# A change to a kernel

A Trainium2 kernel in raw Bass. Each change is traced through the code before it is run; then its result is given, and at the end why.

## The inputs

From the reference program:

~~~python
D_MODEL = 1024
BATCH = 1
SEQ = 2048
DEPTH = 1
DEC_BATCH = 8
DEC_SEQ = 8
PAST_LEN = 4096
PAGE_SIZE = 128
HD = 64
N_ATT_HEADS = D_MODEL // 128
ATT_WIDTH = N_ATT_HEADS * HD
MLSTM_HEADS = 4
MLSTM_WIDTH = D_MODEL - ATT_WIDTH
MLSTM_HD = MLSTM_WIDTH // MLSTM_HEADS
ROT_DIM = HD // 4
ROPE_THETA = 500000.0
DILATED = ((128, 1), (512, 4), (2048, 16))
MAX_WINDOW = 2048
BLOCK = 128
CONV_W = 4
CHUNK = 128
D_FF = 4 * D_MODEL
EPS = 1e-6
IN_SIZES = (ATT_WIDTH, ATT_WIDTH, ATT_WIDTH, 2 * MLSTM_WIDTH, MLSTM_WIDTH, MLSTM_WIDTH, 2 * MLSTM_HEADS)
IN_COLS = sum(IN_SIZES)
IN_SPLITS = tuple(int(s) for s in np.cumsum(IN_SIZES)[:-1])
kernel_name = 'dilated_swa_mlstm_hybrid_step'
_drawn_inputs = setup_inputs
def setup_inputs(seed: int = 0) -> dict:
    key = jax.random.key(seed)
    ks = jax.random.split(key, 20)
    nrm = jax.random.normal
    wb = min(MAX_WINDOW, PAST_LEN)
    f_bias = jnp.linspace(3.0, 6.0, MLSTM_HEADS, dtype=jnp.float32)[None, :] + 0.1 * nrm(ks[9], (DEPTH, MLSTM_HEADS))
    i_bias = 0.1 * nrm(ks[10], (DEPTH, MLSTM_HEADS))
    return {
        'x_prompt': nrm(ks[0], (BATCH, SEQ, D_MODEL), jnp.float32),
        'x_sample': nrm(ks[1], (DEC_BATCH, DEC_SEQ, D_MODEL), jnp.float32),
        'cache_win_k': nrm(ks[2], (DEPTH, DEC_BATCH, wb, N_ATT_HEADS, HD), jnp.float32),
        'cache_win_v': nrm(ks[3], (DEPTH, DEC_BATCH, wb, N_ATT_HEADS, HD), jnp.float32),
        'state_conv': nrm(ks[4], (DEPTH, DEC_BATCH, CONV_W - 1, 2 * MLSTM_WIDTH), jnp.float32),
        'state_C': 0.2 * nrm(ks[5], (DEPTH, DEC_BATCH, MLSTM_HEADS, MLSTM_HD, MLSTM_HD), jnp.float32),
        'state_n': 0.2 * nrm(ks[6], (DEPTH, DEC_BATCH, MLSTM_HEADS, MLSTM_HD), jnp.float32),
        'state_m': jax.random.uniform(ks[7], (DEPTH, DEC_BATCH, MLSTM_HEADS), jnp.float32, 0.0, 4.0),
        'norm1_g': 1.0 + 0.01 * nrm(ks[8], (DEPTH, D_MODEL)),
        'w_in': nrm(ks[11], (DEPTH, D_MODEL, IN_COLS)) * D_MODEL ** -0.5,
        'b_gate': jnp.concatenate([i_bias, f_bias], axis=-1),
        'w_conv': nrm(ks[12], (DEPTH, CONV_W, 2 * MLSTM_WIDTH)) * CONV_W ** -0.5,
        'b_conv': 0.01 * nrm(ks[13], (DEPTH, 2 * MLSTM_WIDTH)),
        'mh_norm_g': 1.0 + 0.01 * nrm(ks[14], (DEPTH, MLSTM_WIDTH)),
        'w_out': nrm(ks[15], (DEPTH, D_MODEL, D_MODEL)) * D_MODEL ** -0.5,
        'norm2_g': 1.0 + 0.01 * nrm(ks[16], (DEPTH, D_MODEL)),
        'w_up': nrm(ks[17], (DEPTH, D_MODEL, D_FF)) * D_MODEL ** -0.5,
        'w_down': nrm(ks[18], (DEPTH, D_FF, D_MODEL)) * D_FF ** -0.5,
        'norm_f_g': 1.0 + 0.01 * nrm(ks[19], (D_MODEL,)),
    }
def setup_inputs(seed=0):
    import zlib
    import numpy as np
    out = dict(_drawn_inputs(seed))
    spreads = {}
    factors = {'norm1_g': 2.942,
     'mh_norm_g': 45.689,
     'norm2_g': 32.355,
     'norm_f_g': 32.677,
     'b_conv': 8.0}
    for name, (base, spread) in spreads.items():
        noise = np.random.default_rng([zlib.crc32(name.encode()), seed]).standard_normal(out[name].shape)
        drawn = base * np.exp(spread * noise) if base else spread * noise
        out[name] = __import__('jax').numpy.asarray(drawn.astype(out[name].dtype))
    for name, factor in factors.items():
        out[name] = (out[name] * factor).astype(out[name].dtype)
    return out
~~~

## The kernel

This version passes the check below. Parts that the changes do not touch are left out, as marked.

~~~python
import itertools
import numpy as np
import concourse.bass as bass
from concourse import mybir
from contextlib import ExitStack
F32 = mybir.dt.float32
F32R = mybir.dt.float32r
BF16 = mybir.dt.bfloat16
ALU = mybir.AluOpType
ACT = mybir.ActivationFunctionType
AX = mybir.AxisListType
P = 128
D = 1024
KC = D // P
SEQ = 2048
DEC_B, DEC_T = 8, 8
NS = DEC_B * DEC_T
# ... lines 18 to 20 left out
H, HD = 8, 64
AW = H * HD
ROT = HD // 4
MH, MD = 4, 128
# ... lines 25 to 28 left out
NEG = -1.0e30
NCH = SEQ // P
QK, KK, VK, OB, VB = range(5)
CONVW = 4
FRONT = 3 * KC * 512 + 2 * D + 2 * (4 + 8 * P) + 2 * (8 * P + NS)
SHARED_AT = FRONT
REC_AT = SHARED_AT + 2184
# ... lines 36 to 43 stand in the diff
        self.eng, self.sem, self.n, self.moved = eng, sem, 0, 0
    def mark(self, ins):
# ... lines 46 to 69 left out
class Norm:
# ... lines 71 to 75 left out
        self.hi, self.lo, self.tr, self.ident = hi, lo, tr, ident
        self.x_in = [sem(f"{tag}_x_in{s}") for s in range(2)]
        self.ssq, self.var, self.root, self.xn_ready, self.turned, self.hi_ready, self.lo_ready = (
            sem(f"{tag}_{n}") for n in ("ssq", "var", "root", "xn", "turned", "hi", "lo"))
    def load(self, sp, T, s, first):
        if not first:
            sp.wait_ge(self.xn_ready, T - 1)
        sp.dma_start(self.xb[:, s], self.rows_of(T)).then_inc(self.x_in[s], 16)
# ... lines 84 to 86 left out
    def act_square(self, act, T, s, half, first):
# ... lines 88 to 91 left out
        self.nc.scalar.activation(self.xn[:, s], self.xb[:, s], ACT.Square,
                                  accum_out=q[:, s, 0:1]).then_inc(self.ssq, 1)
# ... lines 94 to 151 left out
    def head_square(self, act, T):
# ... lines 153 to 155 left out
        self.nc.scalar.activation(self.junk[:, T % 2], self.head_x(T), ACT.Square,
                                  accum_out=self.stats[:, 0, T:T + 1]).then_inc(self.ssq, 1)
# ... lines 158 to 225 left out
    def pe_group(self, pe, n, after=None):
# ... lines 227 to 238 left out
        ins = nc.tensor.matmul(out, al, bh, start=False, stop=(k == n - 1))
# ... lines 240 to 249 left out
        ins = nc.tensor.matmul(out, a, bl, start=False, stop=(k == n - 1))
# ... lines 251 to 253 left out
def project(K):
    nc, sem = K.nc, K.sem
# ... lines 256 to 260 left out
    with ExitStack() as ctx:
        def sb(name, shape, dt=F32):
            return ctx.enter_context(nc.sbuf_tensor("p1_" + name, shape, dt))
# ... lines 264 to 266 left out
        def front(name, at, shape, dt=F32):
# ... lines 268 to 298 left out
        bank = [ctx.enter_context(nc.psum_tensor(f"p1_bank{i}", [P, 512], F32)) for i in range(8)]
        ident = K.ident
        wq_in, wt_in, hi_half, lo_half = sem("p1_wq_in"), sem("p1_wt_in"), sem("p1_hi_half"), sem("p1_lo_half")
        gain_in, state_in, wg_in = sem("p1_gain_in"), sem("p1_state_in"), sem("p1_wg_in")
# ... lines 303 to 501 left out
        def _(act):
# ... lines 503 to 552 left out
            def keep(g, b, t, slot):
# ... lines 554 to 560 left out
                dst = K.win[b] if b in (KK, VK) and T < SEQ // P else K.proj[b]
# ... lines 562 to 884 left out
        self.K, self.bank = K, bank
# ... lines 886 to 909 left out
        K, s, t = self.K, self.s, self.t
        RP, R = self.RP, self.R
        for kind, name in ((0, "ig"), (1, "fg")):
# ... lines 913 to 916 left out
        K, nc, s, t = self.K, self.K.nc, self.s, self.t
# ... lines 918 to 925 left out
        K, nc, s = self.K, self.K.nc, self.s
# ... lines 927 to 934 left out
        K, nc, s, t = self.K, self.K.nc, self.s, self.t
# ... lines 936 to 945 left out
        K, nc, s, t = self.K, self.K.nc, self.s, self.t
# ... lines 947 to 961 left out
        A, s, t = self.K.nc.scalar.activation, self.s, self.t
# ... lines 963 to 969 left out
        A, s, t, own = self.K.nc.scalar.activation, self.s, self.t, self.own
# ... lines 971 to 975 left out
        own.mark(A(self.WTI, self.MP, ACT.Exp, bias=self.NGT))
# ... lines 977 to 1004 left out
        K, s, RP = self.K, self.s, self.RP
# ... lines 1006 to 1013 left out
class Slots:
    BANKS = 4
    FIRST = 3
    def __init__(self):
# ... lines 1018 to 1023 left out
        self.count = len(self.sets)
        span = self.count - self.FIRST
        self.at = {}
# ... lines 1027 to 1029 left out
        order = []
# ... lines 1031 to 1037 left out
        self.place = {group: k for k, group in enumerate(order)}
        self.taken, counts = {}, {"a": 0, "d": 0}
# ... lines 1040 to 1043 left out
        self.order = order
# ... lines 1045 to 1047 left out
        kind, m = piece.rstrip("0123456789"), int(piece.lstrip("Sxinc"))
# ... lines 1049 to 1073 left out
def mix_prompt(K):
    nc, sem = K.nc, K.sem
# ... lines 1076 to 1078 left out
    T = Slots()
    with ExitStack() as ctx:
        def sb(name, shape, dt=F32):
            return ctx.enter_context(nc.sbuf_tensor("mx_" + name, shape, dt))
# ... lines 1083 to 1123 left out
        v_ready = [sem(f"mx_v_ready{a}") for a in range(3)]
# ... lines 1125 to 1161 left out
        def _(sp):
# ... lines 1163 to 1171 left out
            def load_gb(m):
                p = m % 2
                sp.dma_start(gb[:, p], K.ng_rows[MH * m:MH * (m + 1), :].partition_broadcast(P)).then_inc(gb_in[p], 16)
# ... lines 1175 to 1182 left out
            sp.dma_start(mhg[:], K.ins["mh_norm_g"].partition_broadcast(P)).then_inc(s["gain_in"], 16)
            for a in range(3):
                for n in range(LEAD[a]):
                    sp.wait_ge(v_ready[a], n + 1)
                    load_v(a, n + 1)
            for g in range(T.count + 6):
                for m in T.pieces(g - 1, "c"):
                    if m + 2 < NCH:
# ... lines 1191 to 1194 left out
                if g == T.count:
                    for a in range(3):
                        sp.wait_ge(v_ready[a], NCH)
# ... lines 1198 to 1203 stand in the diff
                    sp.dma_start(queries(K.parts[a], a, n), part[a][:, n % 2].rearrange("p h c -> p (h c)")).then_inc(part_out[a][n % 2], 16)
                    if n + LEAD[a] + 1 < NCH:
                        sp.wait_ge(v_ready[a], n + LEAD[a] + 1)
                        load_v(a, n + LEAD[a] + 1)
                if g == 20:
                    sp.wait_ge(s["staged_turned"], 2 * NCH)
                    load_keys(sp, K.k_first, K.ins["cache_kt"], 0, s["next_in"])
                    load_sample_rows(K, sp, s["next_in"])
                for m in T.pieces(g - 5, "in"):
                    sp.wait_ge(s["hb"], m + 1)
                    sp.dma_start(K.mix[m * P:(m + 1) * P, AW:D], hb[:, m % 2].rearrange("p h d -> p (h d)")).then_inc(hb_out[m % 2], 16)
# ... lines 1215 to 1217 left out
        def _(pool):
# ... lines 1219 to 1226 left out
            def values_in(a, n):
# ... lines 1228 to 1230 left out
                g_.tensor_copy(vh[a][:, n % 2, :, 0:HD], v_raw[a][:].rearrange("p (h d) -> p h d", h=H)).then_inc(v_ready[a], 1)
# ... lines 1232 to 1239 left out
            def queries_in(a, n):
                if n >= 2:
                    pool.wait_ge(s["scores"], T.last_set(n - 2, a) + 1)
# ... lines 1243 to 1248 left out
            pool.wait_ge(s["q_out"], NCH)
# ... lines 1250 to 1252 left out
            pool.wait_ge(s["gain_in"], 16)
            for g in range(T.count + 6):
                for m in T.pieces(g - 1, "in"):
# ... lines 1256 to 1262 left out
                    pool.wait_ge(s["gs"], m + 1)
                    if m:
# ... lines 1265 to 1270 stand in the diff
                        values_in(a, n + LEAD[a])
                if g < T.count and T.sets[g][1] and T.sets[g][2] == 0 and T.sets[g][0] + 1 < NCH:
                    queries_in(T.sets[g][1], T.sets[g][0] + 1)
                for m in T.pieces(g - 2, "S"):
                    if m + 1 < NCH:
# ... lines 1276 to 1283 left out
        def _(act):
# ... lines 1285 to 1290 left out
            def exps(g):
# ... lines 1292 to 1294 left out
                for half in range(2):
# ... lines 1296 to 1298 left out
                    ins.then_inc(s["exps"], 1)
            def weights(m):
# ... lines 1301 to 1303 left out
                for h in range(MH):
                    ins = A(wm[:, h], arg[:, h], ACT.Exp, bias=K.tab_p[:, 0, MH * m + h:MH * m + h + 1])
                ins.then_inc(s["wm"], 1)
            act.wait_ge(s["k_out"], NCH)
            exps(0)
            for g in range(T.count + 5):
                for m in T.pieces(g, "x"):
                    act.wait_ge(s["hh"], m)
                    for e in range(2):
# ... lines 1313 to 1316 left out
                                    scale=K.tab_p[:, 1, MH * m + h:MH * m + h + 1])
# ... lines 1318 to 1331 stand in the diff
                        act.wait_ge(s["made"], T.made(T.values(g - 2)[-1]))
# ... lines 1333 to 1338 left out
                for m in T.pieces(g - 2, "in"):
                    act.wait_ge(s["ms"], m + 1)
# ... lines 1341 to 1346 stand in the diff
            v = nc.vector
# ... lines 1348 to 1355 left out
            for n in range(NCH):
# ... lines 1357 to 1360 left out
            def maxes(g):
# ... lines 1362 to 1364 left out
                dve.wait_ge(s["scores"], g + 1)
# ... lines 1366 to 1368 left out
                table = mk[:, 2 * a + 2 - blocks if a < 2 else 4:2 * a + 2 if a < 2 else 5].rearrange("p b k -> p (b k)")
# ... lines 1370 to 1390 left out
                    taken_out(v.tensor_tensor(scT[:], rot[T.bank(("S", m, 0))][:].rearrange("p (h t) -> p h t", h=MH), wm[:], ALU.mult))
# ... lines 1392 to 1447 left out
        def _(pe):
            mm, tp = nc.tensor.matmul, nc.tensor.transpose
# ... lines 1450 to 1464 left out
            def scores(g):
# ... lines 1466 to 1537 left out
class OutHead:
    EARLY = 2
    def __init__(self, K):
        place, sem = K.place, K.sem
        self.K = K
        self.w_hi = place("out_w_hi", 0, [P, KC, D], F32R)
        at = REC_AT + -REC_AT % P
# ... lines 1545 to 1547 left out
        ma0, mb0 = place("out_ma0", at + 9776, [P, AW]), place("out_mb0", at + 10288, [P, AW])
        self.st = place("out_st", at + 10800, [P, 2, 8, 3, H])
        mb1 = place("out_mb1", SHARED_AT + 1584, [P, AW])
        at = 8192
        ma1 = place("out_ma1", LAST_AT + KT * P, [P, AW])
# ... lines 1553 to 1557 left out
        self.small = place("out_small", at + 10240, [P, 8])
        self.w_in = [sem(f"out_w_in{q}") for q in range(4)]
# ... lines 1560 to 1565 stand in the diff
            sem("out_" + n) for n in ("turned", "hi", "lo", "prod_mm", "added"))
    def load_w(self, sp, q):
        sp.dma_start(self.w_raw[:, 2 * q:2 * q + 2], self.K.ins["w_out"][:, 2 * q:2 * q + 2, :]).then_inc(self.w_in[q], 16)
    def load(self, sp, t):
        K, p, rows = self.K, t % 2, slice(t * P, (t + 1) * P)
        sp.dma_start(self.pt[p][:], K.parts[:, rows, :].rearrange("a p (h c) -> p a h c", h=H)).then_inc(self.tile_in[p], 16)
        sp.dma_start(self.mb[p][:], K.mix[rows, AW:D]).then_inc(self.tile_in[p], 16)
# ... lines 1573 to 1598 left out
    def exp(self, act, t):
        act.wait_ge(self.shifted, t + 1)
        S = self.st[:, t % 2]
        self.K.nc.scalar.activation(S[:, 1], S[:, 1], ACT.Exp).then_inc(self.exps, 1)
    def shift(self, dve, chain, t):
        v, p = self.K.nc.vector, t % 2
        neg, S = self.pt[p][:, :, :, HD + 1], self.st[:, p]
# ... lines 1606 to 1611 left out
        q, S = self.pt[p], self.st[:, p]
# ... lines 1613 to 1623 left out
        q, S = self.pt[p], self.st[:, p]
# ... lines 1625 to 1634 left out
        place, sem, nh = K.place, K.sem, self.NH
# ... lines 1636 to 1650 left out
        self.gain2 = place("mlp_gain2", at_lo + 7 * 4 * nh, [P, D])
# ... lines 1652 to 1658 left out
    def load_h(self, sp, K, slot, quarter, g, landed, q=None):
        nh, half = (4 * P, self.NH)[g], quarter // 2
        at, n = (0, nh) if q is None else (q * nh // 2, nh // 2)
# ... lines 1662 to 1668 left out
WT = 10
KT = WT + 1
OLD = WT * P
KEYS = OLD + NS
QW = 32
def sample_tables():
# ... lines 1675 to 1685 left out
    count = d16.astype(np.float32) + d4 + d1
# ... lines 1687 to 1698 left out
class Turns:
    BANKS = 3
    def __init__(self):
        order = [("q", 0, 0), ("new", 0, 0)]
# ... lines 1703 to 1707 left out
        self.place = {g: n for n, g in enumerate(order)}
        self.copied, self.count, counts, n = [], {}, {"a": 0, "d": 0}, 0
        for kind, b, i in order:
# ... lines 1711 to 1714 left out
            counts[by] += 1
            self.copied.append((by, counts[by]))
            n += 1
            self.count[kind, b, i] = n
    def bank(self, kind, b, i):
        return self.place[kind, b, i] % self.BANKS
    def turned(self, kind, b, i):
        return self.count[kind, b, i]
# ... lines 1723 to 1725 left out
        n = self.place[kind, b, i] - self.BANKS
        return self.copied[n] if n >= 0 else None
# ... lines 1728 to 1747 stand in the diff
def sample_key_columns(cache):
    p = np.arange(P)
    late = WB - 512 + 16 * (p // 4) + 8 + 2 * (p % 4)
    pos = np.concatenate([16 * p + r for r in range(8)] + [late + y for y in range(2)])
    return cache[:, pos, :].reshape(DEC_B, OLD, H // 2, P).transpose(0, 3, 2, 1)
def load_keys(sp, dst, turned, b, landed):
    sp.dma_start(dst[:], turned[b]).then_inc(landed, 16)
def load_window(sp, dst, cache, b, landed):
    sp.dma_start(dst[:, 0:8], cache[b].rearrange("(i r) c -> i r c", r=16)[:, 0:8]).then_inc(landed, 16)
    sp.dma_start(dst[:, 8:WT], cache[b, WB - 512:WB, :].rearrange("(i z a y) c -> z i a y c", z=2, a=4, y=2)[1]).then_inc(landed, 16)
# ... lines 1758 to 1763 left out
class SmallHomes:
    def __init__(self, K):
        place, at = K.place, REC_AT + MW
# ... lines 1767 to 1773 left out
    def load_arg(self, K, sp):
        for h in range(MH):
            sp.dma_start(self.arg[:, h].rearrange("p (b t) -> p b t", b=DEC_B),
                         K.ng_sample.rearrange("(b h) t -> h b t", h=MH)[h].partition_broadcast(NS)).then_inc(self.arg_in, 16)
# ... lines 1778 to 1783 left out
def mix_sample(K):
    nc, sem = K.nc, K.sem
# ... lines 1786 to 1789 left out
    T = Turns()
    with ExitStack() as ctx:
        def sb(name, shape, dt=F32):
            return ctx.enter_context(nc.sbuf_tensor("sm_" + name, shape, dt))
        O = K.out
        R = Ring()
        def homes(at, end):
            used = [at]
            def home(name, *shape):
                here, used[0] = used[0], used[0] + -(-int(np.prod(shape[1:])) // 8) * 8
                assert used[0] <= end, name
# ... lines 1801 to 1808 stand in the diff
            return ring[R.home("v", b)][1] if b else K.v_first
        home = homes(SMALL_AT, C_AT)
# ... lines 1811 to 1817 stand in the diff
        small = K.small
# ... lines 1819 to 1828 left out
        bank = K.bank
        SC, PV, ML = (3, 4), 5, (6, 7)
        OP = ML
        s = {n: sem("sm_" + n) for n in (
            "C_out", "tab_in", "new_in", "clear", "pe_ml", "act_ml", "own", "pool_own", "dC", "C_new",
            "hb_ready", "fin", "rows_out", "turned", "copied_a", "copied_d", "scores", "masked", "maxed", "exps", "inverse",
# ... lines 1835 to 1841 stand in the diff
        NML = 3
# ... lines 1843 to 1847 left out
        def mixers_stored(eng):
            for a in range(3):
                for p in range(2):
                    eng.wait_ge(K.part_out[a][p], 16 * (NCH // 2))
            for p in range(2):
                eng.wait_ge(K.hb_out[p], 16 * (NCH // 2))
        @block.sync
        def _(sp):
            def used(kind, b):
                if kind == "k":
                    sp.wait_ge(s["scores"], 4 * b + 3)
                else:
                    sp.wait_ge(s["summed"], b + 1)
            def load(kind, b):
                if R.before(kind, b):
                    used(*R.before(kind, b))
                landed = ring_in[R.home(kind, b)]
                if kind == "k":
                    load_keys(sp, kin(b), K.ins["cache_kt"], b, landed)
                else:
                    load_window(sp, vin(b), K.ins["cache_v"], b, landed)
# ... lines 1869 to 1879 stand in the diff
            sp.wait_ge(s["hb_ready"], 1)
            sp.dma_start(K.mix[S0:S0 + NS, AW:D], obs[:]).then_inc(s["fin"], 16)
# ... lines 1882 to 1887 left out
            load("k", 5)
            sp.wait_ge(s["fin"], 16 * 3)
            O.load_w(sp, 0)
            sp.wait_ge(s["C_out"], 16 * MH)
# ... lines 1892 to 1897 stand in the diff
            O.load(sp, 1)
            load("v", 5)
            O.load_x(sp, 1)
            load("k", 7)
            load("v", 6)
            load("v", 7)
            for t in range(2):
                sp.wait_ge(O.turned, t + 1)
                O.load(sp, t + 2)
# ... lines 1907 to 1941 left out
        def rows(x):
            return P if x < WT else NS
        @block.scalar
        def _(act):
            A = nc.scalar.activation
            nc.scalar.preload_act_table_set(LN_EXP)
# ... lines 1948 to 1958 stand in the diff
                    if i == 0 and b:
                        act.wait_ge(s["summed"], b)
                    w = min(4, WT - 4 * i)
                    A(pT[:, 4 * i:4 * i + w], bank[T.bank("p", b, i)][:, 0:w * P].rearrange("p (x r) -> p x r", x=w),
                      ACT.Copy).then_inc(s["copied_a"], 1)
            act.wait_ge(s["turned"], T.turned("q", 0, 0))
# ... lines 1965 to 1971 left out
            own.mark(A(Cs[:, :, MD:VW].rearrange("p e a -> p (e a)"), bank[ML[0]][:, 0:BH], ACT.Copy))
# ... lines 1973 to 1981 left out
            def hi(t):
# ... lines 1983 to 1988 left out
            for b in range(1, DEC_B):
                if b in (6, 7):
                    hi(b - 6)
                probs(b - 1)
                exps(b)
                if b == 2:
                    act.wait_ge(s["own"], MEAN_SQUARE)
# ... lines 1996 to 2001 stand in the diff
                if b in (5, 6):
                    O.exp(act, b - 5)
# ... lines 2004 to 2010 stand in the diff
            chain = Chain(dve, s["own"])
            def bc(ap, w):
                return ap.rearrange("p (h a) -> p h a", a=1).broadcast_to([NS, MH, w])
            def masked(b, c):
                p, n = b % 2, 4 * b + c
                w = min(512, OLD - 512 * c) if c < 3 else NS
                dve.wait_ge(s["scores"], n + 1)
                if b == 0 and c in (0, 3):
                    dve.wait_ge(s["new_in" if c else "tab_in"], 16)
                if c == 0 and b >= 2:
# ... lines 2021 to 2027 stand in the diff
                dve.wait_ge(s["masked"], 4 * b + 4)
# ... lines 2029 to 2039 left out
            def probs(b):
                for i in (1, 3):
                    dve.wait_ge(s["turned"], T.turned("p", b, i))
# ... lines 2043 to 2049 left out
            def second_half(b, between=None):
# ... lines 2051 to 2054 left out
                dve.wait_ge(s["exps"], b + 1)
# ... lines 2056 to 2113 left out
            def blended(t):
                O.shift(dve, O.chain, t)
                O.combine(dve, O.chain, t)
# ... lines 2117 to 2123 left out
            blended(0)
# ... lines 2125 to 2127 left out
            blended(1)
# ... lines 2129 to 2133 left out
            def last_tiles():
                blended(2)
# ... lines 2136 to 2142 stand in the diff
            mm, tp = nc.tensor.matmul, nc.tensor.transpose
            ident = K.ident
# ... lines 2145 to 2148 left out
            def scores(b, ci):
                n = 4 * b + ci
                w = min(512, OLD - 512 * ci) if ci < 3 else NS
# ... lines 2152 to 2156 left out
                ins.then_inc(s["scores"], 1)
            def first_half(b, groups=None):
                if b:
                    pe.wait_ge(ring_in[R.home("k", b)], R.landing["k", b])
                for ci in range(3):
                    if ci:
                        scores(b, ci - 1)
# ... lines 2164 to 2166 left out
                scores(b, 2)
                scores(b, 3)
            def second_half(b, between=None):
                p = b % 2
                pe.wait_ge(s["exps"], b + 1)
                for i in range(4):
                    dst = open_group("p", b, i)
# ... lines 2174 to 2182 stand in the diff
                if b == 0:
                    pe.wait_ge(s["vnew_in"], 16)
# ... lines 2185 to 2188 left out
                if b:
                    pe.wait_ge(ring_in[R.home("v", b)], R.landing["v", b])
                else:
                    pe.wait_ge(K.v_first_in, 32)
# ... lines 2193 to 2243 left out
            def turn(t):
                pe.wait_ge(O.mixed, t + 1)
                for e in range(2):
                    dst = open_group("m", t, e)
# ... lines 2248 to 2271 left out
def project_out(K):
    nc, sem = K.nc, K.sem
    NP = SEQ // P
    HEAD = NP + 1
    with ExitStack() as ctx:
        O, M = K.out, K.to_mlp
        xt, xn, small, xg = O.xt, O.xn, O.small, M.xg
        bank = K.bank
        x_in = O.x_in
# ... lines 2281 to 2288 stand in the diff
        @block.sync
        def _(sp):
# ... lines 2291 to 2294 left out
            for t in range(NP + 1):
                sp.wait_ge(turned, t + 1)
                if 4 <= t + 2 < NP:
                    O.load(sp, t + 2)
# ... lines 2299 to 2305 stand in the diff
                if 1 <= t and t + 2 <= NP:
                    sp.wait_ge(ssq, t)
                    sp.wait_ge(gained, t)
# ... lines 2309 to 2316 left out
                    M.load_h(sp, K, (0, 2, 4, 5)[q], q, 0, M.h_in[q])
            sp.dma_start(M.wu_raw0[:, 0:7:2], K.ins["w_up"][0].rearrange("p (a c) -> p a c", a=4)).then_inc(M.wu_in, 16)
# ... lines 2319 to 2325 stand in the diff
                    pool.wait_ge(scaled, n)
                g.tensor_tensor(xg[:], xt[n % 3][:], M.gain2[:], ALU.mult).then_inc(gained, 1)
        @block.scalar
        def _(act):
            A = nc.scalar.activation
            nc.scalar.preload_act_table_set(LN_EXP)
            def hi(t):
                p, w = t % 2, width(t)
                act.wait_ge(turned, t + 1)
# ... lines 2335 to 2343 left out
            def norm_hi(n):
                p = (n + 1) % 2
                act.wait_ge(n_turned, n + 1)
# ... lines 2347 to 2350 left out
                ins.then_inc(n_hi, 1)
                act.wait_ge(n_hi, n + 1)
# ... lines 2353 to 2357 left out
            for t in range(NP + 3):
                if 0 <= t - 1 < HEAD:
                    n = t - 1
                    act.wait_ge(added, 2 * n + 2)
                    if n:
                        act.wait_ge(n_turned, n)
                    A(xn[:], xt[n % 3][:], ACT.Square, accum_out=small[:, 0:1]).then_inc(ssq, 1)
                if 0 <= t - 1 <= NP:
# ... lines 2366 to 2368 left out
                if 0 <= t - 1 < HEAD:
                    n = t - 1
                    act.wait_ge(var, n + 1)
# ... lines 2372 to 2378 stand in the diff
                if 0 <= t - 1 < HEAD:
                    n = t - 1
                    act.wait_ge(newton, n + 1)
                    act.wait_ge(gained, n + 1)
                    A(xn[:], xg[:], ACT.Copy, scale=small[:, 7:8]).then_inc(scaled, 1)
                if t == HEAD:
                    norm_hi(t - 2)
                if t == NP:
                    act.wait_ge(x2_out[2], 16 * 5)
                    act.wait_ge(gained, NP - 1)
                    act.wait_ge(O.mixed, NP)
# ... lines 2390 to 2395 left out
        def _(dve):
# ... lines 2397 to 2399 left out
            def lo(t):
                p, w = t % 2, width(t)
                dve.wait_ge(hi_ready, t + 1)
                for e in range(2):
                    dst = O.mT_lo[:, p, 4 * e:4 * e + 4, 0:P] if t < NP else O.mT_hi[:, p, 4 * e:4 * e + 4, NS:2 * NS]
# ... lines 2405 to 2415 left out
            def add_last():
                x, part = xt[NP % 3], slice(0, NS)
                dve.wait_ge(x_in[NP % 3], 16 * (NP // 3) + 16)
                for e in range(2):
                    dve.wait_ge(prod_mm, 2 * NP + e + 1)
# ... lines 2421 to 2431 left out
            def inverse_root(n):
                q = small
                dve.wait_ge(root, 2 * n + 2)
                chain.link(v.tensor_scalar(q[:, 5:6], q[:, 3:4], q[:, 3:4], q[:, 1:2], ALU.mult, ALU.mult))
                chain.link(v.tensor_scalar(q[:, 6:7], q[:, 5:6], -0.5, 1.5, ALU.mult, ALU.add))
                if n:
                    dve.wait_ge(scaled, n)
                v.tensor_scalar(q[:, 7:8], q[:, 6:7], q[:, 3:4], None, ALU.mult).then_inc(newton, 1)
            for t in range(NP + 2):
                if O.EARLY <= t - 1 < NP:
# ... lines 2442 to 2448 stand in the diff
                    v.tensor_scalar(small[:, 1:2], small[:, 0:1], 1.0 / D, EPS, ALU.mult, ALU.add).then_inc(var, 1)
                if 0 <= t - 1 < HEAD:
                    inverse_root(t - 1)
                if t - 1 == NP:
# ... lines 2453 to 2457 left out
                    M.own_n = up_chain.n
# ... lines 2459 to 2465 stand in the diff
                for k in {13: (0,), 14: (1,), 15: (2, 3)}.get(t, ()):
                    h_sum(k)
        @block.tensor
        def _(pe):
            def turn(t):
                p, w = t % 2, width(t)
                if t < NP:
# ... lines 2473 to 2477 left out
                if 0 <= t - 3 < HEAD:
                    pe.wait_ge(n_hi, t - 2)
# ... lines 2480 to 2483 left out
                ins.then_inc(turned, 1)
            def norm_turn(n):
                p = (n + 1) % 2
                pe.wait_ge(scaled, n + 1)
                pe.wait_ge(lo_ready, min(n + 2, NP + 1))
                if n == NP:
                    pe.wait_ge(n_hi, n - 1)
# ... lines 2491 to 2522 left out
        ins = nc.tensor.matmul(out, al, bh, start=False, stop=k == n - 1, skip_group_check=not fresh)
# ... lines 2524 to 2528 left out
def mlp(K):
    nc, sem = K.nc, K.sem
    M = K.to_mlp
# ... lines 2532 to 2544 left out
    place = K.place
# ... lines 2546 to 2551 left out
    bank = K.bank
# ... lines 2553 to 2579 left out
    mm = sem("mlp_mm")
# ... lines 2581 to 2601 left out
    order = [(0, kb, p) for kb in range(8) for p in range(4)]
# ... lines 2603 to 2606 left out
        st = Step()
        st.g, st.kb, st.p, st.kbi, st.n = g, kb, p, 8 * g + kb, len(steps)
        st.m = None if p is None else pairs
        st.mm0 = steps[-1].mm0 + (3 if steps[-1].p is None else 7) if steps else 7 * S0
        st.po0 = steps[-1].po0 + (3 if steps[-1].p is None else 7) if steps else 0
        st.prior = made_by.get((g, p))
# ... lines 2613 to 2619 left out
    for st in steps:
# ... lines 2621 to 2646 left out
        st = pair[m]
# ... lines 2648 to 2769 left out
        for st in steps:
# ... lines 2771 to 2828 left out
        for st in steps:
# ... lines 2830 to 2836 left out
        A = nc.scalar.activation
# ... lines 2838 to 2973 left out
        for st in steps:
# ... lines 2975 to 3008 left out
    def _(dve):
# ... lines 3010 to 3019 left out
        def low_of(i, g, q):
# ... lines 3021 to 3027 left out
            to, raw, hi = ((g_lo, g_raw, g_hi), (h_lo, h_raw, h_hi))[g]
# ... lines 3029 to 3185 left out
        def final_var(F, cols, count, rows=P):
# ... lines 3187 to 3197 left out
        for st in steps:
# ... lines 3199 to 3252 left out
    def _(pe):
        for s in range(S0):
# ... lines 3255 to 3258 left out
            hi, lo = ((g_hi, g_lo), (h_hi, h_lo))[g]
# ... lines 3260 to 3292 left out
        for st in steps:
# ... lines 3294 to 3328 left out
def mixers(K):
    with ExitStack() as ctx:
        def sb(name, shape):
            return ctx.enter_context(K.nc.sbuf_tensor("shared_" + name, shape, F32))
        K.k_first, K.k_second = K.place("k_first", K0_AT, [P, H // 2, OLD]), K.place("k_second", B_AT, [P, H // 2, OLD])
        K.v_first, K.Cs = K.place("v_first", V0_AT, [P, WT, AW]), K.place("sm_Cs", C0_AT, [P, DEC_B * MH, MD + 1])
        K.C = sb("C", [P, MH, MD + 1])
        K.qs, K.knew = sb("qs", [NS, AW]), sb("knew", [NS, AW])
        K.mq, K.mkk = sb("mq", [P, MH, NS]), sb("mkk", [P, MH, NS])
        K.n32 = sb("n32", [DEC_B * MH, MD])
        K.state_out, K.mix_out = K.sem("state_out"), K.sem("mix_out")
        K.small = SmallHomes(K)
        K.part_out = [[K.sem(f"mx_part_out{a}{p}") for p in range(2)] for a in range(3)]
        K.hb_out = [K.sem(f"mx_hb_out{p}") for p in range(2)]
        K.to_mlp = MlpHead(K)
        K.mlp_sems = K.sem_count()
        K.out = OutHead(K)
        K.k_second_in, K.v_first_in, K.C_in = K.sem("k_second_in"), K.sem("v_first_in"), K.sem("sm_C_in")
# ... lines 3347 to 3349 left out
        K.bank = [K.ctx.enter_context(K.nc.psum_tensor(f"bank{i}", [P, 512], F32)) for i in range(8)]
# ... lines 3351 to 3371 left out
def hybrid_step(nc, ins, outs, debug=None):
    K = Kernel()
    K.nc, K.o = nc, outs
    K.x, K.norm1_g, K.rot, K.w_gate, K.b_gate = (ins[n] for n in ("x", "norm1_g", "rot", "w_gate", "b_gate"))
    K.w_conv, K.b_conv, K.k_scale, K.state_conv = (ins[n] for n in ("w_conv", "b_conv", "k_scale", "state_conv"))
    K.w_qk, K.w_tok, K.ins = ins["w_qk"], ins["w_tok"], ins
    K.new_conv_prompt = outs["conv_prompt"].rearrange("a b w c -> (a b w) c")
    K.new_conv_sample = outs["conv_sample"].rearrange("a b w c -> (a b w) c")
    def dram(name, shape):
        kind = "ExternalOutput" if debug and name in debug else "Internal"
        return nc.dram_tensor(name, shape, F32, kind=kind).ap()
# ... lines 3383 to 3388 left out
    K.copy_cache, K.copy_pieces = copy_cache, pieces
    K.proj = dram("proj", (5, ROWS, AW))
    K.win = {KK: outs["win_k_prompt"].rearrange("a z s h d -> (a z s) (h d)"),
             VK: outs["win_v_prompt"].rearrange("a z s h d -> (a z s) (h d)")}
# ... lines 3393 to 3410 left out
    with ExitStack() as ctx:
        stage_sems = []
        def sem(name):
            stage_sems.append(nc.alloc_semaphore(name=name))
            return stage_sems[-1]
        K.sem, K.ctx = sem, ctx
        K.ident = ctx.enter_context(nc.sbuf_tensor("ident", [P, P], F32))
# ... lines 3418 to 3434 left out
        with nc.sbuf_tensor("front", [P, FRONT], F32):
# ... lines 3436 to 3501 left out
~~~

## The check

Each version is built for the chip and then run in the instruction-level simulator with its race detector on. The run must end, and the outputs must be finite and agree with the reference within bounds. A version can fail by a data race, a semaphore race, a deadlock, NaN or inf, wrong values, a read of memory that it has not written, or a refusal by the build. The simulator fills memory that was never written with NaN and refuses most reads of bytes that still belong to an earlier tile.

## Change 1, to the kernel above

~~~diff
--- before.py
+++ after.py
@@ -36,8 +36,8 @@
 REC = 11680
 TOP = REC_AT + REC
 LO_AT = 32
-K0_AT, V0_AT, C0_AT = 12288, 22656, 28288
-B_AT, A_AT, SMALL_AT, C_AT, LAST_AT = 32512, 37632, 42752, 46464, 52480
+K0_AT, V0_AT, C0_AT, GAIN_AT = 12288, 22656, 28288, 51456
+B_AT, A_AT, SMALL_AT, C_AT, LAST_AT = TOP, 37552, 42672, 46272, 52480
 LN_EXP = "natural_log_exp_and_others"
 class Chain:
     def __init__(self, eng, sem):
@@ -1198,6 +1198,7 @@
                     sp.wait_ge(s["scores"], T.count)
                     load_keys(sp, K.k_second, K.ins["cache_kt"], 1, K.k_second_in)
                     K.small.load_rows(K, sp)
+                    load_window(sp, K.v_first, K.ins["cache_v"], 0, K.v_first_in)
                 if 2 <= g < T.count + 2 and T.sets[g - 2][4]:
                     n, a = T.sets[g - 2][0:2]
                     after(sp, T.taken[T.values(g - 2)[-1]])
@@ -1265,6 +1266,11 @@
                         pool.wait_ge(s["hb"], m)
                     g_.tensor_tensor(hg[:].rearrange("p h d -> p (h d)"), hh[:].rearrange("p h d -> p (h d)"), gs[:],
                                      ALU.mult).then_inc(s["hg"], 1)
+                    if m + 1 == NCH:
+                        pool.wait_ge(s["scores"], T.count)
+                        for h in range(MH):
+                            pool.dma_start(K.Cs[:].rearrange("p (b h) c -> p b h c", h=MH)[:, :, h, 0:MD],
+                                           K.ins["state_C"][:, h].rearrange("b d e -> d b e")).then_inc(K.C_in, 16)
                 if 2 <= g < T.count + 2 and T.sets[g - 2][4]:
                     n, a = T.sets[g - 2][0:2]
                     if n + LEAD[a] < NCH:
@@ -1318,14 +1324,6 @@
                         ins.then_inc(s["taken_a"], 1)
                 if g + 1 < T.count:
                     exps(g + 1)
-                if g + 1 == T.count:
-                    act.wait_ge(s["scores"], T.count)
-                    for a in range(3):
-                        act.wait_ge(v_ready[a], NCH)
-                    for h in range(MH):
-                        act.dma_start(K.Cs[:].rearrange("p (b h) c -> p b h c", h=MH)[:, :, h, 0:MD],
-                                      K.ins["state_C"][:, h].rearrange("b d e -> d b e")).then_inc(K.C_in, 16)
-                    load_window(act, K.v_first, K.ins["cache_v"], 0, K.v_first_in)
                 if g < T.count:
                     act.wait_ge(s["made"], T.made(("pt", g, 0)))
                     if g >= 2:
@@ -1341,6 +1339,8 @@
                     A(sm[:, 3], sm[:, 2], ACT.Ln).then_inc(s["rms"], 1)
                     act.wait_ge(s["rms"], 2 * m + 1)
                     A(sm[:, 4], sm[:, 3], ACT.Exp, scale=-0.5).then_inc(s["rms"], 1)
+            for a in range(3):
+                act.wait_ge(v_ready[a], NCH)
             K.small.load_arg(K, act)
         @block.vector
         def _(dve):
@@ -1560,6 +1560,7 @@
         self.w_hi_ready = [sem(f"out_w_hi{q}") for q in range(4)]
         self.w_lo_ready = [sem(f"out_w_lo{q}") for q in range(4)]
         self.tile_in = [sem(f"out_tile_in{q}") for q in range(2)]
+        self.gain_in = sem("out_gain_in")
         self.shifted, self.exps, self.mixed, self.own = (sem("out_" + n) for n in ("shifted", "exps", "mixed", "own"))
         self.x_in = [sem(f"out_x_in{q}") for q in range(3)]
         self.turned, self.hi_ready, self.lo_ready, self.prod_mm, self.added = (
@@ -1728,20 +1729,21 @@
 class Ring:
     HOMES = 3
     def __init__(self):
-        order = [("k", 1), ("k", 2)]
-        for b in range(1, DEC_B):
-            order.append(("v", b))
-            if b + 2 < DEC_B:
-                order.append(("k", b + 2))
+        order = [("k", 1), ("k", 2), ("v", 1), ("v", 2)]
+        for b in range(4, DEC_B):
+            order += [("k", b), ("v", b - 1)]
+        order.append(("v", DEC_B - 1))
         self.order = order
         self.place = {g: n for n, g in enumerate(order)}
-        self.landing, counts = {}, [0] * self.HOMES
+        self.landing, counts = {("k", 3): 16}, [0] * self.HOMES
         for n, (kind, b) in enumerate(order):
             counts[n % self.HOMES] += 16 if kind == "k" else 32
             self.landing[kind, b] = counts[n % self.HOMES]
     def home(self, kind, b):
-        return self.place[kind, b] % self.HOMES
+        return self.HOMES if (kind, b) == ("k", 3) else self.place[kind, b] % self.HOMES
     def before(self, kind, b):
+        if (kind, b) == ("k", 3):
+            return "k", 0
         n = self.place[kind, b] - self.HOMES
         return self.order[n] if n >= 0 else None
 SAMPLE_ROWS = 5
@@ -1801,8 +1803,8 @@
                 return K.place("sm_" + name, here, list(shape))
             return home
         ring = [(K.place(f"sm_ring_k{n}", at, [P, PAIRS, OLD]), K.place(f"sm_ring_v{n}", at, [P, WT, AW]))
-                for n, at in enumerate((B_AT, A_AT, C_AT))]
-        assert B_AT + WT * AW <= A_AT and A_AT + WT * AW <= SMALL_AT and C_AT + WT * AW <= LAST_AT
+                for n, at in enumerate((B_AT, A_AT, C_AT, K0_AT))]
+        assert B_AT + WT * AW <= A_AT and A_AT + WT * AW <= SMALL_AT and C_AT + WT * AW <= GAIN_AT
         def kin(b):
             return ring[R.home("k", b)][0] if b > 1 else (K.k_first, K.k_second)[b]
         def vin(b):
@@ -1811,7 +1813,9 @@
         vnew, knT = home("vnew", NS, AW), home("knT", P, PAIRS, NS)
         mask, mask_new = home("mask", P, OLD), home("mask_new", P, DEC_B, NS)
         osb, st = home("osb", P, DEC_B, 2 * HD), home("st", P, 2, 8)
-        pr = K.place("sm_pr", 10272, [P, 2, KEYS])
+        pr_even, pr_first, pr_odd = (K.place("sm_pr" + n, at, [P, KEYS]) for n, at in (("", 10272), ("_first", 8320), ("_odd", 10272 + KEYS)))
+        def pr(b):
+            return pr_even if b % 2 == 0 else pr_first if b < 4 else pr_odd
         qz = K.place("sm_qz", 17408, [P, DEC_B, PAIRS, QW])
         pT = K.place("sm_pT", LAST_AT, [P, KT, P])
         qs, knew, mq, mkk, n32, Cs = K.qs, K.knew, K.mq, K.mkk, K.n32, K.Cs
@@ -1835,7 +1839,7 @@
             "summed", "o_ready", "vnew_in", "kwm", "n_turned", "n_rows", "m_turned", "m_hi", "m_lo")}
         s["arg_in"], s["ml_in"] = small.arg_in, small.ml_in
         s["C_in"] = K.C_in
-        ring_in = [K.k_second_in] + [sem(f"sm_ring_in{n}") for n in range(1, Ring.HOMES)]
+        ring_in = [K.k_second_in] + [sem(f"sm_ring_in{n}") for n in range(1, Ring.HOMES + 1)]
         copied = {"a": s["copied_a"], "d": s["copied_d"], "lo0": s["m_lo"], "lo1": O.lo_ready}
         m_turned, m_hi, m_lo = (s["m_turned"], O.turned), (s["m_hi"], O.hi_ready), (s["m_lo"], O.lo_ready)
         block = ctx.enter_context(nc.Block(no_gpsimd_drain=True))
@@ -1869,11 +1873,11 @@
             sp.dma_start(vnew[:], K.proj[VK, S0:S0 + NS, :]).then_inc(s["vnew_in"], 16)
             load("k", 2)
             load("v", 1)
+            load("k", 3)
             mixers_stored(sp)
             for kind, name in ((KK, "k"), (VK, "v")):
                 sp.dma_start(K.o[f"win_{name}_sample"][0].rearrange("b s h d -> b s (h d)")[:, WB - DEC_T:WB, :],
                              K.proj[kind, S0:S0 + NS, :].rearrange("(b t) c -> b t c", b=DEC_B)).then_inc(s["rows_out"], 16)
-            load("k", 3)
             load("v", 2)
             load("k", 4)
             load("v", 3)
@@ -1892,6 +1896,8 @@
             O.load_w(sp, 3)
             O.load(sp, 0)
             load("v", 4)
+            sp.dma_start(K.to_mlp.gain2[:], K.ins["norm2_g"].partition_broadcast(P)).then_inc(O.gain_in, 16)
+            sp.wait_ge(s["turned"], T.turned("p", 3, 3))
             O.load_x(sp, 0)
             load("k", 6)
             sp.wait_ge(K.state_out, 16)
@@ -1948,11 +1954,10 @@
             own = Chain(act, s["act_ml"])
             act.dma_start(mask[:], K.ins["sample_mask"]).then_inc(s["tab_in"], 16)
             act.dma_start(mask_new[:], K.ins["sample_mask_new"]).then_inc(s["new_in"], 16)
-            mixers_stored(act)
             def exps(b):
                 p = b % 2
                 act.wait_ge(s["maxed"], b + 1)
-                A(pr[:, p], pr[:, p], ACT.Exp, bias=st[:, p, 4:5], accum_out=st[:, p, 5:6]).then_inc(s["exps"], 1)
+                A(pr(b)[:], pr(b)[:], ACT.Exp, bias=st[:, p, 4:5], accum_out=st[:, p, 5:6]).then_inc(s["exps"], 1)
             def probs(b):
                 for i in (0, 2):
                     act.wait_ge(s["turned"], T.turned("p", b, i))
@@ -1996,6 +2001,7 @@
                     own.link(A(sm[:, 3], sm[:, 2], ACT.Ln))
                     own.link(A(sm[:, 4], sm[:, 3], ACT.Exp, scale=-0.5))
                 if b == 5:
+                    mixers_stored(act)
                     act.wait_ge(s["C_new"], 12)
                     O.round(act, 2)
                     O.round(act, 3)
@@ -2004,7 +2010,6 @@
             probs(DEC_B - 1)
             O.exp(act, 2)
             hi(2)
-            O.exp(act, 3)
         @block.vector
         def _(dve):
             v = nc.vector
@@ -2021,7 +2026,7 @@
                     dve.wait_ge(s["turned"], T.turned("p", b - 2, 3))
                 at = 512 * c if c < 3 else OLD
                 table = mask[:, at:at + w] if c < 3 else mask_new[:, b]
-                v.tensor_tensor_reduce(pr[:, p, at:at + w], bank[SC[n % 2]][:, 0:w], table, 1.0, 2 * NEG,
+                v.tensor_tensor_reduce(pr(b)[:, at:at + w], bank[SC[n % 2]][:, 0:w], table, 1.0, 2 * NEG,
                                        ALU.add, ALU.max, st[:, p, c:c + 1]).then_inc(s["masked"], 1)
             def maxed(b):
                 p = b % 2
@@ -2136,7 +2141,6 @@
                 O.add(dve, 1, 0, bank[OP[0]][:])
                 lo(2)
                 O.add(dve, 1, 1, bank[OP[1]][:])
-                blended(3)
             second_half(7, last_tiles)
         @block.tensor
         def _(pe):
@@ -2174,9 +2178,9 @@
                     if i < 3:
                         for k in range(min(4, WT - 4 * i)):
                             x = 4 * i + k
-                            ins = tp(dst[:, P * k:P * (k + 1)], pr[:, p, P * x:P * (x + 1)], ident[:])
+                            ins = tp(dst[:, P * k:P * (k + 1)], pr(b)[:, P * x:P * (x + 1)], ident[:])
                     else:
-                        ins = mm(dst[0:NS, 0:P], pr[:, p, OLD:KEYS], ident[:], start=True, stop=True)
+                        ins = mm(dst[0:NS, 0:P], pr(b)[:, OLD:KEYS], ident[:], start=True, stop=True)
                     ins.then_inc(s["turned"], 1)
                 after(pe, T.out("p", b, 2))
                 after(pe, T.out("p", b, 3))
@@ -2281,8 +2285,8 @@
         rows_in = sem("out_rows_in")
         x2_out = M.x2_out
         turned, hi_ready, lo_ready, prod_mm, added = O.turned, O.hi_ready, O.lo_ready, O.prod_mm, O.added
-        gain_in, ssq, var, root, newton, gained, scaled, n_turned, n_hi = (
-            sem("out_n_" + n) for n in ("gain_in", "ssq", "var", "root", "newton", "gained", "scaled", "turned", "hi"))
+        ssq, var, root, newton, gained, scaled, n_turned, n_hi = (
+            sem("out_n_" + n) for n in ("ssq", "var", "root", "newton", "gained", "scaled", "turned", "hi"))
         block = ctx.enter_context(nc.Block(no_gpsimd_drain=True))
         def width(t):
             return P if t < NP else NS
@@ -2299,7 +2303,6 @@
                 if t == 0:
                     O.load_x(sp, 2)
                     sp.wait_ge(K.mix_out, 16 * H)
-                    sp.dma_start(M.gain2[:], K.ins["norm2_g"].partition_broadcast(P)).then_inc(gain_in, 16)
                 if t + 2 == NP:
                     sp.dma_start(O.ma[0][0:NS], K.mix[SEQ:NT, 0:AW]).then_inc(rows_in, 16)
                     sp.dma_start(O.mb[0][0:NS], K.mix[SEQ:NT, AW:D]).then_inc(rows_in, 16)
@@ -2319,7 +2322,7 @@
         @block.gpsimd
         def _(pool):
             g = nc.gpsimd
-            pool.wait_ge(gain_in, 16)
+            pool.wait_ge(O.gain_in, 16)
             for n in range(HEAD):
                 pool.wait_ge(added, 2 * n + 2)
                 if n:
@@ -2372,7 +2375,7 @@
                     A(small[:, 2:3], small[:, 1:2], ACT.Ln).then_inc(root, 1)
                     act.wait_ge(root, 2 * n + 1)
                     A(small[:, 3:4], small[:, 2:3], ACT.Exp, scale=-0.5).then_inc(root, 1)
-                if O.EARLY + 2 <= t + 2 < NP:
+                if O.EARLY < t + 2 < NP:
                     O.exp(act, t + 2)
                 if O.EARLY + 1 <= t + 1 <= NP:
                     hi(t + 1)
@@ -2442,7 +2445,7 @@
                     add(t - 1)
                 elif t - 1 == NP:
                     add_last()
-                if O.EARLY + 2 <= t + 2 < NP:
+                if O.EARLY < t + 2 < NP:
                     O.shift(dve, chain, t + 2)
                 if 0 <= t - 1 < HEAD:
                     dve.wait_ge(ssq, t)
@@ -2459,7 +2462,7 @@
                     dve.wait_ge(M.wu_t, 2)
                     dve.wait_ge(M.first_hi, 2)
                     v.tensor_tensor(M.wu_lo0[:, 0], M.wu_raw0[:, 0], M.wu_hi0[:, 0].bitcast(F32), ALU.subtract).then_inc(M.first_lo, 1)
-                if O.EARLY + 2 <= t + 2 < NP:
+                if O.EARLY < t + 2 < NP:
                     O.combine(dve, chain, t + 2)
                 if O.EARLY + 1 <= t + 1 <= NP:
                     lo(t + 1)
~~~

### Trace

1. Hunks in order.
   - Constants: B_AT = TOP, A_AT, SMALL_AT and C_AT move down; GAIN_AT is new.
   - mix_prompt: the `v_first` load moves from act to sp, the `Cs` loads from act to pool. Act's v_ready waits now stand before `load_arg`.
   - OutHead gains `gain_in`.
   - Ring gets a fourth home holding only ("k",3), at K0_AT.
   - `pr` splits into `pr_even`, `pr_first` and `pr_odd`.
   - `ring_in` has four entries.
   - sp: `load("k",3)` moves up, the gain2 load is added, and a `turned` wait is added before `load_x(sp, 0)`.
   - act: `mixers_stored` moves to b == 5.
   - Tile 3's exp/shift/combine move to project_out, and pool waits `O.gain_in`.

2. Addresses. FRONT = 12288+2048+2056+2176 = 18568, REC_AT = 20752, TOP = 32432.
   - `Cs` ends at 28288 + 32·129 = 32416, under TOP.
   - B 32432+5120 = 37552 = A_AT. A 37552+5120 = 42672 = SMALL_AT.
   - The homes need 512+256+1280+512+1024+16 = 3600, and C_AT − SMALL_AT = 46272 − 42672 = 3600, so `used[0] <= end` holds with nothing over.
   - C ends at 51392 <= 51456, and GAIN_AT + 1024 = 52480 = LAST_AT.
   - The top end is unchanged: `ma1` ends at 52480+1408+512 = 54400 words.
   The asserts hold. The value of `at_lo + 7 * 4 * nh` rests on left-out lines; GAIN_AT fits it only by its name.

3. `v_first` on sp. Does the load lose an order that act gave? Sp at g == T.count waits `v_ready[a]` to NCH and `scores` to T.count, the two waits that act had. They close the same readers; the load is only later. Consumers wait `K.v_first_in` at 32, and load_window makes two increments of 16.

4. `Cs` on pool. Pool waits `scores` T.count but not v_ready. Pool itself issues `values_in`, whose tensor_copy raises v_ready. Can this wait deadlock, with pool still owing `queries_in` or `values_in`? With about k sets per chunk, pieces of chunk 15 begin near FIRST + 15·span/16, about 15k, so `T.pieces(g - 1, "in")` falls at g of at least about 15k+1. `queries_in(a, 15)` was issued at chunk 14's sets. `values_in` of chunk 15 was issued at chunk 14's end or sooner, because LEAD is at least 1 if values run ahead. The exact slots are left out; the printed lines show no cycle. Should pool's own v_raw reads be unfinished, only an overlap of `Cs` with v_raw would matter, and those homes are left out.

5. Is a pool DMA legal? It is a plain fp32 copy of 512-byte runs, 1024 per DMA. The Trainium skill's DMA page lets GpSimd issue plain DMAs through software descriptors whose rings use an SBUF carveout. SBUF extends to 54400 words = 217600 bytes, beyond the usual 208 KiB usable, so the carveout must be configured smaller here; that configuration is left out. Whether another pool DMA exists in left-out lines cannot be told. This remains an open risk.

6. Ring by hand. Order: k1 k2 v1 v2 k4 v3 k5 v4 k6 v5 k7 v6 v7.
   - Home 0: k1 16, v2 48, k5 64, v5 96, v7 128.
   - Home 1: k2 16, k4 32, v4 64, k7 80.
   - Home 2: v1 32, v3 64, k6 80, v6 112.
   - Home 3: k3 16.
   Sp issues k2, v1, k3, v2, k4, v3, k5, v4, k6, v5, k7, v6, v7, the same order per home. Each load waits its predecessor: v2 on scores 7, k4 on scores 11, v3 on summed 2. `load("k",3)` gets before = ("k",0), so it waits scores 3, the three reads of `k_first`; the fourth score reads the new keys. `ring_in[3]` exists.

7. `pr` split. K0 covers 12288..17408. `pr_odd` is 11616..12960, overlapping k3, and is used only for b = 5 and 7, after PE has finished scores of b = 3: `masked(5, c)` waits scores of at least 21. `pr_first` is 8320..9664 for b = 1 and 3. Does a tile-x load land there early? The new line `sp.wait_ge(s["turned"], T.turned("p", 3, 3))` precedes `O.load_x(sp, 0)`, and `load_x` 1 follows on sp. PE's turn of b = 3 follows exps(3), so every access of `pr_first` is closed. The reuse wait of masked on b−2's turn still holds: b = 3 waits for turn 1, and b = 5 has a fresh buffer.

8. Does the new sp wait hang? PE needs k4 and v2 for that stretch, both issued earlier; v3, k5 and v4 precede it also. Turn 3 comes before PE needs k6. No cycle.

9. act's `mixers_stored` at b == 5. Earlier act and DVE writes (pr, qz, pT) are no longer behind the stores of part and hb. Do those buffers overlap part or hb? Their homes are left out. K0, V0 and C0 are loaded inside mix_prompt, and k2 into A, vnew into SMALL and v1 into C are issued before sp's own `mixers_stored`, so those spans are free. What remains is the front and LAST_AT. The surviving wait stands before `O.round`, whose target `w_hi` covers [0, 8192). No printed line puts part or hb under pr or pT.

10. Gain. `M.gain2` is written after sp's `mixers_stored`, increments `O.gain_in` by 16, and pool waits 16 in project_out. C ends at 51392, below GAIN_AT, so later ring loads miss it. The old semaphore name goes from list and wait together.

11. Tile 3. Sample drops `blended(3)` and `O.exp(act, 3)`. In project_out `O.EARLY < t + 2` starts at t = 1 with t+2 = 3. DVE t = 1: shift(3), ssq, var, inverse root, combine(3). Act t = 1: Square after added 2, then var, Ln, Exp, exp(3), which waits shifted 4; DVE raised that earlier. Combine then finds exps 4. `lo(3)` and `hi(3)` come at t = 2. `O.load(sp, 3)` remains in mix_sample. All three conditions changed alike; no tile is missed or done twice.

12. The ring counts, overlaps and tile-3 hand-over close. The riskiest new access is the write of `pr_first` and k3 beside old users, closed by the `turned` wait of b = 3 and scores 3. Open points are the pool DMA and the late `mixers_stored`, both resting on left-out lines. The forecast is a pass; a data race would be the likeliest failure.

Verdict before the run: it passes the check (chance of passing: 66 in 100).

### Result

The version passed the check. It also gave the right result on a Trainium2 chip.

## Why change 1 passed

A near version failed with a data race:

~~~text
RaceCondition: Single-core race (core 0)
WRITE(sm_pr_12324) without proper synchronization with prior op WRITE(sm_ring_k3_12316) that updates sm_ring_in3 to 16, but this WRITE only waited on sm_ring_in3 >= 0 since its last clear or decrement (16 increments before that are not counted). The prior op is SDMA packets on HWDGE queue of SP (qSPDynamicHW) engines 0,1,2,3,4,5,6,7,8,9,10,11,12,13,14,15 (#448 on engine 0).
[cut]
~~~

From that version to this one:

~~~diff
--- before.py
+++ after.py
@@ -1814,5 +1814,7 @@
         mask, mask_new = home("mask", P, OLD), home("mask_new", P, DEC_B, NS)
         osb, st = home("osb", P, DEC_B, 2 * HD), home("st", P, 2, 8)
-        pr = K.place("sm_pr", 10272, [P, 2, KEYS])
+        pr_even, pr_first, pr_odd = (K.place("sm_pr" + n, at, [P, KEYS]) for n, at in (("", 10272), ("_first", 8320), ("_odd", 10272 + KEYS)))
+        def pr(b):
+            return pr_even if b % 2 == 0 else pr_first if b < 4 else pr_odd
         qz = K.place("sm_qz", 17408, [P, DEC_B, PAIRS, QW])
         pT = K.place("sm_pT", LAST_AT, [P, KT, P])
@@ -1896,4 +1898,5 @@
             load("v", 4)
             sp.dma_start(K.to_mlp.gain2[:], K.ins["norm2_g"].partition_broadcast(P)).then_inc(O.gain_in, 16)
+            sp.wait_ge(s["turned"], T.turned("p", 3, 3))
             O.load_x(sp, 0)
             load("k", 6)
@@ -1955,5 +1958,5 @@
                 p = b % 2
                 act.wait_ge(s["maxed"], b + 1)
-                A(pr[:, p], pr[:, p], ACT.Exp, bias=st[:, p, 4:5], accum_out=st[:, p, 5:6]).then_inc(s["exps"], 1)
+                A(pr(b)[:], pr(b)[:], ACT.Exp, bias=st[:, p, 4:5], accum_out=st[:, p, 5:6]).then_inc(s["exps"], 1)
             def probs(b):
                 for i in (0, 2):
@@ -2024,5 +2027,5 @@
                 at = 512 * c if c < 3 else OLD
                 table = mask[:, at:at + w] if c < 3 else mask_new[:, b]
-                v.tensor_tensor_reduce(pr[:, p, at:at + w], bank[SC[n % 2]][:, 0:w], table, 1.0, 2 * NEG,
+                v.tensor_tensor_reduce(pr(b)[:, at:at + w], bank[SC[n % 2]][:, 0:w], table, 1.0, 2 * NEG,
                                        ALU.add, ALU.max, st[:, p, c:c + 1]).then_inc(s["masked"], 1)
             def maxed(b):
@@ -2176,7 +2179,7 @@
                         for k in range(min(4, WT - 4 * i)):
                             x = 4 * i + k
-                            ins = tp(dst[:, P * k:P * (k + 1)], pr[:, p, P * x:P * (x + 1)], ident[:])
+                            ins = tp(dst[:, P * k:P * (k + 1)], pr(b)[:, P * x:P * (x + 1)], ident[:])
                     else:
-                        ins = mm(dst[0:NS, 0:P], pr[:, p, OLD:KEYS], ident[:], start=True, stop=True)
+                        ins = mm(dst[0:NS, 0:P], pr(b)[:, OLD:KEYS], ident[:], start=True, stop=True)
                     ins.then_inc(s["turned"], 1)
                 after(pe, T.out("p", b, 2))
~~~

The tightest place is the early `load("k", 3)` into the new ring home at `K0_AT`. That home covers words 12288 to 17408. `before` returns `("k", 0)`, so the load waits only for `scores` 3.

In the near version `pr` was `[P, 2, KEYS]` at 10272. With KEYS = 1344 its odd half covered 11616 to 12960, so its last 672 words lay inside k3. The odd row b = 1 is written while k3 is loading or still needed. The message names exactly `sm_pr` against `sm_ring_k3`, with `sm_ring_in3` waited only at 0. The first pair is likely `masked(1, 1)`, which writes 12128 to 12640; the message does not name b.

The deciding rule comes from the code and the message: PE waits for k3 only at b = 3, so a score wait of b = 1 carries no order with that DMA.

This version sends b = 1 and 3 to `pr_first`, 8320 to 9664. `pr_odd` serves only b = 5 and 7. `masked(5, 0)` waits `scores` 21, which follows PE's wait on `ring_in[3]` and its reads of k3. The added `sp.wait_ge(s["turned"], T.turned("p", 3, 3))` holds `O.load_x(sp, 0)` until PE's last reads of `pr_first`. That this load touches those words is likely, its home being left out; dropping the wait alone was not run.

The trace in hindsight. The forecast was right. Step 7 decided it: it placed `pr_odd` over K0, tied its first use to `scores` 21 and so to the end of k3's reads, and tied the end of `pr_first` to the new `turned` wait. Whether a tile-x load lands on `pr_first` rested on left-out homes of the tile loads. Step 4's slot estimate, step 5's descriptor carveout, step 9's homes of part and hb and step 2's home of `gain2` also rested on left-out lines. The checker's pass and the correct chip result raise no objection to any of these. The pool DMA is thereby shown to build and run, though one right chip result does not prove the late `mixers_stored` safe on every schedule.

To carry over. When a load is moved earlier into a reused region, list every buffer whose words overlap that region, per half or per iteration, and check that the load waits for their earlier reads and writes, and that each later write to it in the new interval waits, directly or through another engine, for the load and its readers.
